# A change to a kernel

A Trainium2 kernel in raw Bass for eight cores. Each change is traced through the code before it is run; then its result is given, and at the end why.

## The reference

~~~python
import jax, jax.numpy as jnp
from jax import lax
import numpy as np
D_MODEL = 4096
BATCH = 4
SEQ = 4096
DEPTH = 1
MEM_LEN = 256
MIX_WIDTH = D_MODEL
GROUP_DIM = 128
CONV_WIDTH = MIX_WIDTH // 2
SCONV_WIDTH = MIX_WIDTH - CONV_WIDTH
N_CONV_GROUPS = CONV_WIDTH // GROUP_DIM
N_SCONV_HEADS = SCONV_WIDTH // GROUP_DIM
IN_WIDTH = 2 * CONV_WIDTH + 3 * SCONV_WIDTH
CONV_KERNEL = 31
SHORT_KERNEL = 3
FFN_KERNEL = 3
D_FF = ((8 * D_MODEL // 3 + 255) // 256) * 256
N_XATTN_HEADS = 4
XATTN_HEAD_DIM = D_MODEL // N_XATTN_HEADS
EPS = 1e-6
kernel_name = "hybrid_conformer_shortconv_xattn_convffn"
def rms_norm(x, g):
    xf = x.astype(jnp.float32)
    y = xf * lax.rsqrt(jnp.mean(xf * xf, axis=-1, keepdims=True) + EPS)
    return (y * g.astype(jnp.float32)).astype(x.dtype)
def group_layer_norm(x, g, b, group):
    shape = x.shape
    xf = x.astype(jnp.float32).reshape(*shape[:-1], shape[-1] // group, group)
    mu = jnp.mean(xf, axis=-1, keepdims=True)
    xc = xf - mu
    var = jnp.mean(xc * xc, axis=-1, keepdims=True)
    y = (xc * lax.rsqrt(var + EPS)).reshape(shape)
    return (y * g.astype(jnp.float32) + b.astype(jnp.float32)).astype(x.dtype)
def causal_dwconv(x, w):
    K = w.shape[0]
    T = x.shape[1]
    xp = jnp.pad(x, ((0, 0), (K - 1, 0), (0, 0)))
    y = xp[:, 0:T, :] * w[0]
    for k in range(1, K):
        y = y + xp[:, k:k + T, :] * w[k]
    return y
def setup_inputs(seed: int = 0) -> dict:
    key = jax.random.key(seed)
    ks = jax.random.split(key, 24)
    def nrm(k, shape, scale):
        return jax.random.normal(k, shape, jnp.float32) * scale
    def gain(k, shape):
        return 1.0 + 0.02 * jax.random.normal(k, shape, jnp.float32)
    L = DEPTH
    return {
        "x": nrm(ks[0], (BATCH, SEQ, D_MODEL), 1.0),
        "mem": nrm(ks[1], (BATCH, MEM_LEN, D_MODEL), 1.0),
        "g_mix": gain(ks[2], (L, D_MODEL)),
        "w_in": nrm(ks[3], (L, D_MODEL, IN_WIDTH), D_MODEL ** -0.5),
        "conv_a_w": nrm(ks[4], (L, CONV_KERNEL, CONV_WIDTH), CONV_KERNEL ** -0.5),
        "conv_a_b": nrm(ks[5], (L, CONV_WIDTH), 0.02),
        "ln_a_g": gain(ks[6], (L, CONV_WIDTH)),
        "ln_a_b": nrm(ks[7], (L, CONV_WIDTH), 0.02),
        "conv_b_w": nrm(ks[8], (L, SHORT_KERNEL, SCONV_WIDTH), SHORT_KERNEL ** -0.5),
        "w_out": nrm(ks[9], (L, MIX_WIDTH, D_MODEL), MIX_WIDTH ** -0.5),
        "g_xattn": gain(ks[10], (L, D_MODEL)),
        "g_mem": gain(ks[11], (D_MODEL,)),
        "w_q": nrm(ks[12], (L, D_MODEL, D_MODEL), D_MODEL ** -0.5),
        "w_k": nrm(ks[13], (L, D_MODEL, D_MODEL), D_MODEL ** -0.5),
        "w_v": nrm(ks[14], (L, D_MODEL, D_MODEL), D_MODEL ** -0.5),
        "w_o": nrm(ks[15], (L, D_MODEL, D_MODEL), D_MODEL ** -0.5),
        "g_ffn": gain(ks[16], (L, D_MODEL)),
        "w_gate": nrm(ks[17], (L, D_MODEL, D_FF), D_MODEL ** -0.5),
        "w_up": nrm(ks[18], (L, D_MODEL, D_FF), D_MODEL ** -0.5),
        "conv_f_w": nrm(ks[19], (L, FFN_KERNEL, D_FF), FFN_KERNEL ** -0.5),
        "w_down": nrm(ks[20], (L, D_FF, D_MODEL), D_FF ** -0.5),
        "g_final": gain(ks[21], (D_MODEL,)),
    }
def reference(x, mem, g_mix, w_in, conv_a_w, conv_a_b, ln_a_g, ln_a_b, conv_b_w,
              w_out, g_xattn, g_mem, w_q, w_k, w_v, w_o, g_ffn, w_gate, w_up,
              conv_f_w, w_down, g_final):
    B, T, D = x.shape
    M = mem.shape[1]
    memn = rms_norm(mem, g_mem)
    splits = [CONV_WIDTH, 2 * CONV_WIDTH, 2 * CONV_WIDTH + SCONV_WIDTH,
              2 * CONV_WIDTH + 2 * SCONV_WIDTH]
    h = x
    for l in range(DEPTH):
        xn = rms_norm(h, g_mix[l])
        proj = xn @ w_in[l]
        a_val, a_gate, b_gate, c_gate, b_h = jnp.split(proj, splits, axis=-1)
        u = a_val * jax.nn.sigmoid(a_gate)
        u = causal_dwconv(u, conv_a_w[l]) + conv_a_b[l]
        u = jax.nn.silu(group_layer_norm(u, ln_a_g[l], ln_a_b[l], GROUP_DIM))
        v = b_gate * causal_dwconv(c_gate * b_h, conv_b_w[l])
        mix = jnp.concatenate([u, v], axis=-1)
        h = h + mix @ w_out[l]
        xn = rms_norm(h, g_xattn[l])
        q = (xn @ w_q[l]).reshape(B, T, N_XATTN_HEADS, XATTN_HEAD_DIM)
        k = (memn @ w_k[l]).reshape(B, M, N_XATTN_HEADS, XATTN_HEAD_DIM)
        vm = (memn @ w_v[l]).reshape(B, M, N_XATTN_HEADS, XATTN_HEAD_DIM)
        s = jnp.einsum('bthd,bmhd->bhtm', q.astype(jnp.float32), k.astype(jnp.float32))
        p = jax.nn.softmax(s * (XATTN_HEAD_DIM ** -0.5), axis=-1).astype(vm.dtype)
        o = jnp.einsum('bhtm,bmhd->bthd', p, vm).reshape(B, T, D)
        h = h + o @ w_o[l]
        xn = rms_norm(h, g_ffn[l])
        g = causal_dwconv(xn @ w_gate[l], conv_f_w[l])
        f = jax.nn.silu(g) * (xn @ w_up[l])
        h = h + f @ w_down[l]
    return rms_norm(h, g_final)
~~~

## The kernel

This version passes the check below. Parts that the changes do not touch are left out, as marked.

~~~python
import numpy as np
from collections import deque
from contextlib import ExitStack
import concourse.bass as bass
import concourse.mybir as mybir
from concourse.bass_utils import run_bass_kernel_spmd
F32 = mybir.dt.float32
BF16 = mybir.dt.bfloat16
ALU = mybir.AluOpType
AF = mybir.ActivationFunctionType
AX = mybir.AxisListType
D = 4096
SEQ = 4096
TOK_CORE = 2048
HALO = 32
HT = 1024
MEM = 256
INW = 10240
DFF = 11008
FC = 86
EPS = 1e-6
NW = 6
AW = 1058
NSLOT = 130
DP = [(0, 16), (16, 16), (32, 12), (44, 16), (60, 16), (76, 10)]
P_GMIX, P_GX, P_GF, P_GFIN, P_GMEM = 0, 32, 64, 96, 128
P_CAW = 160
P_CAB = P_CAW + 16 * 31
P_LNG = P_CAB + 16
P_LNB = P_LNG + 16
P_CBW = P_LNB + 16
P_CFW = P_CBW + 48
P_MASK = P_CFW + FC * 3
P_EPS = P_MASK + 1
NPAR = P_EPS + 1
class T:
    __slots__ = ("name", "w", "r", "dsem", "dcount")
    def __init__(self, name):
        self.name = name
        self.w = None
        self.r = {}
        self.dsem = None
        self.dcount = 0
class Eng:
    def __init__(self, name):
        self.name = name
        self.count = 0
        self.ops = []
        self.waited = {}
class Prog:
    def __init__(self):
        self.engs = {n: Eng(n) for n in ("pe", "act", "dve", "pool", "sp")}
        self.dsems = []
    def _deps(self, eng, reads, writes):
        need = {}
        def add(ev):
            if ev is None:
                return
            sk, v = ev
            if sk == "pe" and eng.name == "pe":
                return
            if eng.waited.get(sk, 0) < v and need.get(sk, 0) < v:
                need[sk] = v
        for t in reads:
# ... lines 65 to 72 left out
    def op(self, en, fn, reads=(), writes=()):
# ... lines 74 to 76 left out
        ev = (en, eng.count)
        eng.ops.append(("op", fn, waits, None))
        for t in reads:
            if t.r.get(ev[0], 0) < ev[1]:
# ... lines 81 to 85 left out
    def dma(self, en, out, in_, semT, reads=(), writes=()):
        eng = self.engs[en]
        waits = self._deps(eng, reads, writes)
        if semT.dsem is None:
            semT.dsem = "d%d" % len(self.dsems)
            self.dsems.append(semT.dsem)
        semT.dcount += 1
        ev = (semT.dsem, 16 * semT.dcount)
        def fn(e):
            i = e.dma_start(out=out, in_=in_)
            return i, i
        eng.ops.append(("dma", fn, waits, semT.dsem))
        for t in reads:
            if t.r.get(ev[0], 0) < ev[1]:
                t.r[ev[0]] = ev[1]
        for t in writes:
            t.w = ev
            t.r = {}
        return ev
    def wait_all(self, en, tiles):
        eng = self.engs[en]
        waits = self._deps(eng, [], tiles)
        eng.ops.append(("wait", None, waits, None))
    def emit(self, nc, es):
        sems = {}
        for n in list(self.engs) + self.dsems:
            sems[n] = es.enter_context(nc.semaphore("s_" + n))
        block = es.enter_context(nc.Block())
        hw = {"pe": block.tensor, "act": block.scalar, "dve": block.vector,
              "pool": block.gpsimd, "sp": block.sync}
        def make(en):
            eng = self.engs[en]
            def body(e):
                for kind, fn, waits, sig in eng.ops:
                    if kind == "wait":
                        for sk, v in waits:
                            e.wait_ge(sems[sk], v)
                        continue
                    if kind == "dma" or len(waits) == 0:
                        for sk, v in waits:
                            e.wait_ge(sems[sk], v)
# ... lines 127 to 140 left out
class BG:
    def __init__(self):
        self.q = deque()
    def add(self, cost, fn):
        self.q.append((cost, fn))
    def run(self, budget):
        while self.q and budget > 0:
            cost, fn = self.q.popleft()
            fn()
            budget -= cost
    def drain(self):
        self.run(1e9)
def build():
    nc = bass.Bass("TRN2", target_bir_lowering=False)
    def din(name, shp):
        return nc.dram_tensor(name, shp, F32, kind="ExternalInput").ap()
    xin = din("xin", [32, 128, HALO + TOK_CORE])
    memin = din("memin", [16, 128, 2 * MEM])
    par_d = din("params", [128, NPAR])
    id_d = din("ident", [128, 128])
    w_in = din("w_in", [80, 128, 4096])
    w_out = din("w_out", [32, 128, 4096])
    w_qt = din("w_q", [4, 16, 128, 2048])
    w_k = din("w_k", [32, 128, 4096])
    w_v = din("w_v", [32, 128, 4096])
    w_o = din("w_o", [4, 16, 128, 2048])
    w_gate = din("w_gate", [FC, 128, 4096])
    w_up = din("w_up", [FC, 128, 4096])
    w_down = din("w_down", [32, 128, FC * 128])
    out_f = nc.dram_tensor("out", [2, 32 * 128 * HT], F32, kind="ExternalOutput").ap()
    out0 = out_f[0].rearrange("(c p t) -> c p t", c=32, p=128)
    out1 = out_f[1].rearrange("(b p t) -> b p t", b=2, p=128)
    def scrd(name, shp, dt):
        return nc.dram_tensor(name, shp, dt, kind="Internal").ap()
    h0_scr = scrd("h0_scr", [32, 128, 64 + HT], F32)
    h1_scr = scrd("h1_scr", [2, 128, 32 * 512], F32)
    hx_scr = scrd("hx_scr", [32, 128, HT], BF16)
    mix_scr = scrd("mix_scr", [32, 128, 2 + TOK_CORE], BF16)
    f0_scr = scrd("f0_scr", [128, FC * HT], BF16)
    f1_scr = scrd("f1_scr", [2, 128, FC * 512], BF16)
    kt_scr = scrd("kt_scr", [4, 128, 8 * MEM], BF16)
    vt_scr = scrd("vt_scr", [4, 128, 8 * MEM], BF16)
    g_scr = scrd("g_scr", [2, 128, 64 * MEM], BF16)
    vw_scr = scrd("vw_scr", [32, 128, 8 * 128], BF16)
    pg = Prog()
    es = ExitStack()
    es.enter_context(nc.allow_low_precision("bf16 matmul operands with fp32 PSUM accumulation"))
    def sb(name, shape, dt):
        return es.enter_context(nc.sbuf_tensor(name, shape, dt))
    NR0 = 32 * (HALO + HT)
    NR1 = 32 * (HT + 2)
    RR = sb("RR", [128, NR0 + NR1], BF16)
    R = [RR[:, 0:NR0].rearrange("p (c t) -> p c t", c=32), RR[:, NR0:NR0 + NR1].rearrange("p (c t) -> p c t", c=32)]
    wsl = [sb("wsl%d" % i, [128, 2048], BF16) for i in range(NW)]
    par = sb("par", [128, NPAR], F32)
    identB = sb("identB", [128, 128], BF16)
    onesB = sb("onesB", [128, 128], BF16)
    onesF = sb("onesF", [128, 128], F32)
    xs0 = sb("st0", [128, HALO + HT], F32)
    st = [xs0[:, 0:HT + 2], sb("st1", [128, HT], F32)[:, :]]
    hst = [sb("hst%d" % i, [128, HT + 2], F32) for i in range(2)]
    uhist = sb("uhist", [128, 16, 30], F32)
    cbhist = sb("cbhist", [128, 16, 2], F32)
    ghist = sb("ghist", [128, FC, 2], F32)
    misc = sb("misc", [128, 2 * HT + 4], BF16)
    arena = sb("arena", [128, 4, AW], F32)
    yc = sb("yc", [128, HT + 2], F32)
    a3f = sb("a3f", [128, 2304], BF16)
    sm = sb("sm", [128, 36], F32)
    ps = es.enter_context(nc.psum_tensor("ps", [128, 8, 512], F32))
    RT = [[T("R%d_%d" % (i, c)) for c in range(32)] for i in range(2)]
    RgT = [[T("Rg%d_%d" % (i, c)) for c in range(8)] for i in range(2)]
    wT = [T("w%d" % i) for i in range(NW)]
    parT, constT = T("par"), T("const")
    stT = [T("st0"), T("st1")]
    hstT = [T("hst0"), T("hst1")]
    uhT = [T("uh%d" % j) for j in range(16)]
    cbhT = [T("cbh%d" % j) for j in range(16)]
    ghT = [T("gh%d" % j) for j in range(FC)]
    kvoT = [T("kvo0"), T("kvo1")]
    arT = [T("ar%d" % i) for i in range(4)]
    ycT = T("yc")
    sqT, mixoT = T("sq"), T("mixo")
    smT = T("sm")
    bkT = [T("bk%d" % i) for i in range(8)]
    hD = [[T("hD%d_%d" % (i, c)) for c in range(32)] for i in range(2)]
    mixD = [[T("mixD%d_%d" % (i, c)) for c in range(32)] for i in range(2)]
    fD = [[T("fD%d_%d" % (i, c)) for c in range(FC)] for i in range(2)]
    ktD = [T("ktD%d" % i) for i in range(32)]
    vtD = [T("vtD%d" % i) for i in range(32)]
    gD = [[T("gD%d_%d" % (i, j)) for j in range(16)] for i in range(4)]
    vwD = [[T("vwD%d_%d" % (i, h)) for h in range(4)] for i in range(16)]
    u_, y_, cb_, sg_ = [arena[:, i, :] for i in range(4)]
    uT, yT, cbT, sgT = arT
    kvo = [misc[:, 0:512], misc[:, 512:1024]]
    sq_ = a3f[:, 0:1056]
    mixo = a3f[:, 1152:2208]
    psf = ps[:, :, :].rearrange("p a b -> p (a b)")
    IN = [(3, 352, 0), (2, 512, 0)]
    ST = [(3, 342, 30), (2, 512, 0)]
    MN = [(2, 512, 32), (2, 512, 0)]
    NST = [HT + 2, HT]
    HB = [0, HT + 2]
    def hap(H, oc):
        if H == 0:
            return h0_scr[oc][:, 62:64 + HT]
        return h1_scr[:, :, oc * 512:(oc + 1) * 512].rearrange("b p t -> p b t")
    def h2(ap, H):
        return ap if H == 0 else ap.rearrange("p (b t) -> p b t", b=2)
    def acc(H):
        if H == 0:
            i = nxt("acc0", 2)
            return [3 * i, 3 * i + 1, 3 * i + 2]
        i = nxt("acc1", 3)
        return [2 * i, 2 * i + 1]
    def av(bk, nb, n):
        return ps[:, bk[0]:bk[0] + nb, 0:n]
    def bT(bk):
        return [bkT[b] for b in bk]
    def v(ap, nb):
        return ap.rearrange("p (b n) -> p b n", b=nb)
    def pc(col):
        return par[:, col:col + 1]
    cnt = {"w": 0, "acc0": 0, "acc1": 0, "kv": 0, "ring": 0, "aux": 0, "tb": 0}
    def nxt(key, n):
        i = cnt.get(key, 0) % n
        cnt[key] = i + 1
        return i
    def act(out, in_, func, reads, writes, **kw):
        def fn(e):
            i = e.activation(out=out, in_=in_, func=func, **kw)
            return i, i
        pg.op("act", fn, reads=reads, writes=writes)
    def tt(out, in0, in1, op, reads, writes):
        def fn(e):
            i = e.tensor_tensor(out=out, in0=in0, in1=in1, op=op)
            return i, i
        pg.op("dve", fn, reads=reads, writes=writes)
    def stt(out, in0, scalar, in1, op0, op1, reads, writes):
        def fn(e):
            i = e.scalar_tensor_tensor(out=out, in0=in0, scalar=scalar, in1=in1, op0=op0, op1=op1)
            return i, i
        pg.op("dve", fn, reads=reads, writes=writes)
    def ts(out, in0, s1, s2, op0, op1, reads, writes):
        def fn(e):
            if s2 is None:
                i = e.tensor_scalar(out=out, in0=in0, scalar1=s1, scalar2=None, op0=op0)
            else:
                i = e.tensor_scalar(out=out, in0=in0, scalar1=s1, scalar2=s2, op0=op0, op1=op1)
            return i, i
        pg.op("dve", fn, reads=reads, writes=writes)
    def recip(out, in_, reads, writes):
        def fn(e):
            i = e.reciprocal(out=out, in_=in_)
            return i, i
        pg.op("dve", fn, reads=reads, writes=writes)
    def mms(lst, reads, writes):
        def fn(e):
            first = last = None
            for (out, lhsT, rhs, s, t) in lst:
                last = e.matmul(out, lhsT=lhsT, rhs=rhs, start=s, stop=t)
                if first is None:
                    first = last
            return first, last
        pg.op("pe", fn, reads=reads, writes=writes)
    def trs(lst, reads, writes):
        def fn(e):
            first = last = None
            for (out, in_, idn) in lst:
                last = e.transpose(out, in_, idn)
                if first is None:
                    first = last
            return first, last
        pg.op("pe", fn, reads=reads, writes=writes)
    def wload(src, n):
        si = nxt("w", NW)
        pg.dma("pool", wsl[si][:, 0:n], src, wT[si], reads=(), writes=(wT[si],))
        return si
    def wload_bf(src, n, dT):
        si = nxt("w", NW)
        pg.dma("pool", wsl[si][:, 0:n], src, wT[si], reads=dT, writes=(wT[si],))
        return si
    def chunk(wd, oc, H, r, geo, k0, nk, bk=None):
        nb, n, base = geo
        bk = acc(H) if bk is None else bk
# ... lines 326 to 339 left out
    def ring(name):
        lst = ring_lists[name]
        for _ in lst:
            rec = lst[nxt("ring_" + name, len(lst))]
            if rec[2].name not in busy:
                busy.add(rec[2].name)
                return rec
        raise RuntimeError("no free buffer")
    def free(rec):
        busy.discard(rec[2].name)
# ... lines 350 to 361 left out
    def f_init(e):
        e.memset(onesB[:, :], 1.0 / 128.0)
        e.memset(cb_[:, 0:32], 0.0)
        i = e.memset(onesF[:, :], 1.0 / 128.0)
        return i, i
    pg.op("dve", f_init, writes=[constT, cbT])
    def rstd_from(psap, psT, dst, dT):
        act(dst, psap, AF.Sqrt, psT + [parT], [dT], bias=pc(P_EPS), scale=1.0 / 32.0)
        recip(dst, dst, [], [dT])
    def inherit(dst, srcs):
        for t in srcs:
            evs = list(t.r.items()) + ([t.w] if t.w is not None else [])
            for sk, val in evs:
                if dst.r.get(sk, 0) < val:
                    dst.r[sk] = val
# ... lines 377 to 414 left out
    def memf(c):
        return R[1][:, c // 2, (c % 2) * 512:(c % 2 + 1) * 512].bitcast(F32)
    def memn(c):
        return R[1][:, 16 + c // 4, (c % 4) * MEM:(c % 4 + 1) * MEM]
    def mem_items(bg):
        def load():
            for g in range(4):
                pg.dma("sp", R[1][:, 4 * g:4 * g + 4, 0:1024].bitcast(F32),
                       memin[4 * g:4 * g + 4].rearrange("c p t -> p c t"), RgT[1][g],
                       writes=RT[1][4 * g:4 * g + 4])
        bg.add(0.1, load)
        def sqs(c):
            act(sq_[:, 0:MEM], memf(c), AF.Square, [RT[1][c // 2]], [sqT])
            mms([(ps[:, 7, 0:MEM], onesB[:, :], sq_[:, 0:MEM], c == 0, c == 31)], [sqT, constT], [bkT[7]])
# ... lines 429 to 431 left out
        def nm(c):
            stt(memn(c), memf(c), pc(P_GMEM + c), st[1][:, 0:MEM],
                ALU.mult, ALU.mult, [RT[1][c // 2], stT[1], parT], [RT[1][16 + c // 4]])
        for c in range(32):
            bg.add(0.45, lambda c=c: nm(c))
    def kv_unit(wd, dstD, dscr, e_):
        bk, bkt = aux_bank()
        dst = ps[:, bk, 0:256]
        for kh in range(2):
            si = wload(wd[e_][:, kh * 2048:(kh + 1) * 2048], 2048)
            mms([(dst, wsl[si][:, kk * 128:(kk + 1) * 128], memn(kh * 16 + kk),
                  kh == 0 and kk == 0, kh == 1 and kk == 15) for kk in range(16)],
                [wT[si]] + RT[1][16 + kh * 4:20 + kh * 4], bkt)
        kb = nxt("kv", 2)
        act(kvo[kb][:, 0:MEM], dst, AF.Copy, bkt, [kvoT[kb]])
        pg.dma("act", dscr[e_ // 8][:, (e_ % 8) * MEM:(e_ % 8 + 1) * MEM], kvo[kb][:, 0:MEM], kvoT[kb],
               reads=(kvoT[kb],), writes=(dstD[e_],))
    def aux_bank():
        i = 6 + nxt("aux", 2)
        return i, [bkT[i]]
    KT = hst[0][:, 0:HT].bitcast(BF16)
    VT = hst[1][:, 0:HT].bitcast(BF16)
    def kt_load(h):
        if h < 4:
            pg.dma("sp", KT, kt_scr[h], hstT[0], reads=ktD[8 * h:8 * h + 8], writes=(hstT[0],))
    def vt_load(h):
        if h < 4:
            pg.dma("sp", VT, vt_scr[h], hstT[1], reads=vtD[8 * h:8 * h + 8], writes=(hstT[1],))
    def g_unit(h, dp):
        bk, bkt = aux_bank()
        si = wload(w_qt[h, dp], 2048)
# ... lines 463 to 475 left out
        si = wload(w_o[h, db], 2048)
# ... lines 477 to 488 left out
    def stat_finish(H, bk=None):
        nb, n, _ = ST[H]
        bk = acc(H) if bk is None else bk
        mms([(ps[:, bk[b], 0:n], onesF[:, :], st[H][:, b * n:(b + 1) * n], True, True) for b in range(nb)],
            [stT[H], constT], bT(bk))
        rstd_from(av(bk, nb, n), bT(bk), v(st[H][:, :], nb), stT[H])
    def xstat_items(bg):
        bufs = {}
        def load(c):
            rec = ring("in")
            pg.dma("sp", rec[0][:, 0:HT], xin[c][:, HALO + HT:HALO + 2 * HT], rec[2], writes=rec[1])
            bufs[c] = rec
# ... lines 501 to 517 left out
    def norm_items(bg, H, gcol, r, srcs, rname, lead=1):
        bufs = {}
        n, base = NST[H], ST[H][2]
        def load(c):
            rec = ring(rname)
            src, dT = srcs(c)
            pg.dma("sp", rec[0][:, 0:n], src, rec[2], reads=dT, writes=rec[1])
            bufs[c] = rec
        def item(c):
            if c == 0:
                for q in range(lead):
                    load(q)
            if c + lead < 32:
                load(c + lead)
            rec = bufs.pop(c)
            free(rec)
            buf, bT_, _ = rec
            stt(R[r][:, c, base:base + n], buf[:, 0:n], pc(gcol + c), st[H][:, :], ALU.mult, ALU.mult,
                bT_ + [stT[H], parT], [RT[r][c]])
        for c in range(32):
            bg.add(1.25, lambda c=c: item(c))
    def load_R(r, scr, dT, H, nk, rbase, c0, n, k0=0):
        out = []
        for g in range((nk + 3) // 4):
            m = min(4, nk - 4 * g)
            def fn(g=g, m=m):
                pg.dma("sp", R[r][:, 4 * g:4 * g + m, rbase:rbase + n],
                       scr[k0 + 4 * g:k0 + 4 * g + m, :, c0:c0 + n].rearrange("c p t -> p c t"),
                       RgT[r][g], reads=dT[H][k0 + 4 * g:k0 + 4 * g + m], writes=RT[r][4 * g:4 * g + m])
            out.append(fn)
        return out
    fT = [T("f%d" % i) for i in range(NSLOT)]
    fsem = [T("fsem%d" % i) for i in range(24)]
    def f_loads(b, k0, k1):
        out = []
        k = k0
        while k < k1:
            s0 = (86 * b + k) % NSLOT
            m = min(8, k1 - k, NSLOT - s0)
            def fn(k=k, s0=s0, m=m):
                if b < 2:
                    g = 86 * b + k
                    src, rd = f0_scr[:, g * 512:(g + m) * 512], fD[0][g // 2:(g + m + 1) // 2]
                else:
                    src, rd = f1_scr[b - 2][:, k * 512:(k + m) * 512], fD[1][k:k + m]
                pg.dma("sp", RR[:, s0 * 512:(s0 + m) * 512], src, fsem[nxt("fsem", 24)], reads=rd,
                       writes=fT[s0:s0 + m])
            out.append(fn)
            k += m
        return out
    def ln_a1(jj, bk=None):
        H = jj // 16
        nb, n, _ = ST[H]
        o = 0 if H == 0 else 2
        bk = acc(H) if bk is None else bk
        mms([(ps[:, bk[b], 0:n], onesF[:, :], y_[:, o + b * n:o + (b + 1) * n], True, True)
             for b in range(nb)], [yT, constT], bT(bk))
        return bk
    def ln_a2(jj, bk):
        H = jj // 16
        nb, n, _ = ST[H]
        o = 0 if H == 0 else 2
        w = nb * n
        tt(v(yc[:, 0:w], nb), v(y_[:, o:o + w], nb), av(bk, nb, n), ALU.subtract, [yT] + bT(bk), [ycT])
        act(sq_[:, 0:w], yc[:, 0:w], AF.Square, [ycT], [sqT])
    def ln_b(jj, bk=None):
        H, j = jj // 16, jj % 16
        nb, n, _ = ST[H]
# ... lines 586 to 595 left out
    def conv_items(cq, j, H):
        w0 = 2 if H else 0
        n = HT if H else HT + 2
        colw = P_CAW + j * 31
        def first():
            ts(y_[:, w0:w0 + n], u_[:, w0:w0 + n], pc(colw), pc(P_CAB + j), ALU.mult, ALU.add, [uT, parT], [yT])
        def tap(k):
            stt(y_[:, w0:w0 + n], u_[:, w0 + k:w0 + k + n], pc(colw + k), y_[:, w0:w0 + n], ALU.mult, ALU.add,
                [uT, parT], [yT])
        cq.add(1.0, first)
        for k in range(1, 31):
            cq.add(1.0, lambda k=k: tap(k))
    cq = BG()
    def mix_group(jj, slot_hook):
        H, j = jj // 16, jj % 16
        ga = IN[H]
        gb_ = ((3, 343, 27), IN[1])[H]
        def wchunk(oc, geo):
            if oc in early and H == 0:
                return early.pop(oc)
            return chunk(w_in, oc, H, H, geo, 0, 32)
        def rs(ap, aT):
            if H == 0:
                tt(ap, ap, xs0[:, HALO + HT - ap.shape[1]:HALO + HT], ALU.mult, [stT[0]], aT)
        nb, n, o = gb_
        W = nb * n
# ... lines 622 to 640 left out
        col = P_CBW + j * 3
# ... lines 642 to 652 left out
        W = nb * n
# ... lines 654 to 674 left out
    def mix_tail(oc):
        if oc == 0:
            ln_b(30, [6, 7])
        if oc < 3:
            cq.run(8)
        elif oc == 3:
            cq.drain()
            ln_a2(31, ln_a1(31, [6, 7]))
        elif oc == 4:
            ln_b(31, [6, 7])
    def res_chunk(H, oc, pv, bks, nb, rec, first, stv, bf=None):
# ... lines 686 to 704 left out
    def xload(H, rname):
        rec = ring(rname)
        def go(oc):
            c0 = 30 + HB[H]
            pg.dma("sp", rec[0][:, 0:NST[H]], xin[oc][:, c0:c0 + NST[H]], rec[2], writes=rec[1])
            return rec
        return go
    def hload(H, oc, rec):
        pg.dma("sp", h2(rec[0][:, 0:NST[H]], H), hap(H, oc), rec[2], reads=(hD[H][oc],), writes=rec[1])
        return rec
    def out_stage0():
        nb, n, _ = ST[0]
        bufs = {}
        for q in range(2):
            bufs[q] = xload(0, "o0")(q)
        for oc in range(32):
            bk = chunk(w_out, oc, 0, 0, ST[0], 0, 32)
            if oc + 2 < 32:
                bufs[oc + 2] = xload(0, "o0")(oc + 2)
            res_chunk(0, oc, av(bk, nb, n), bT(bk), nb, bufs.pop(oc), oc == 0, st[0][:, :],
                      bf=(R[1][:, oc, 0:HT + 2], [RT[1][oc]], None))
            mix_tail(oc)
    XB = [5, 6]
    def out1_units():
        bufs = {}
        def unit(oc):
            if oc == 0:
                bufs[0] = xload(1, "x1")(0)
            if oc + 1 < 32:
                bufs[oc + 1] = xload(1, "x1")(oc + 1)
            bk = chunk(w_out, oc, 1, 1, ST[1], 0, 32, bk=XB)
            res_chunk(1, oc, av(bk, 2, 512), bT(bk), 2, bufs.pop(oc), oc == 0, st[1][:, :],
                      bf=(sq_[:, 0:HT], [sqT], None))
            pg.dma("act", hx_scr[oc], sq_[:, 0:HT], sqT, reads=(sqT,), writes=(hxD[oc],))
        return [lambda oc=oc: unit(oc) for oc in range(32)]
    P_ = a3f
    TW = (114, 128)
    PT_T = ([sqT, mixoT], [sqT])
    def stat_col(H):
        tw = TW[H]
        nt = (9, 8)[H]
        bk, bkt = aux_bank() if H == 0 else (7, [bkT[7]])
        mms([(ps[0:tw, bk, 2 * i:2 * i + 2], st[H][:, i * tw:(i + 1) * tw], onesF[:, 0:2], True, True)
             for i in range(nt)], [stT[H], constT], bkt)
        rc = sm[0:tw, 24:24 + nt]
        act(rc, ps[0:tw, bk, 0:2 * nt].rearrange("p (t u) -> p t u", u=2)[:, :, 0], AF.Sqrt, bkt + [parT], [smT],
            bias=par[0:tw, P_EPS:P_EPS + 1], scale=1.0 / 32.0)
        recip(rc, rc, [], [smT])
        ts(rc, rc, 1.0 / 32.0, None, ALU.mult, None, [], [smT])
# ... lines 754 to 768 left out
        for (dst, src, b_, a_) in ev:
            act(dst, src, AF.Copy, [b_], [a_])
    def s_unit(H, p, tg, b0, mid=None):
# ... lines 772 to 792 left out
        def fm(e):
            i = e.reduce_max(out=sm[0:tw, 0:nt], in_=S3, axis=AX.X)
            return i, i
# ... lines 796 to 804 left out
    NPF = 12
    def pf_rec(i):
        o = (8 + 2 * i) * 1056
        return (RR[:, o:o + 2052].bitcast(F32), RT[0][8 + 2 * i:10 + 2 * i], pfT[i])
    pfT = [T("pf%d" % i) for i in range(NPF)]
    def s_stage0():
        stat_col(0)
        bufs = {i: pf_rec(i) for i in range(NPF)}
        pend = None
        for ui, (p, tg) in enumerate([(p, tg) for p in range(2) for tg in ((0, 3), (3, 3), (6, 3))]):
            s_unit(0, p, tg, 3 * (ui % 2), mid=None if pend is None else (lambda a=pend: t_unit(0, *a)))
            for i in (2 * ui, 2 * ui + 1):
                hload(0, i, bufs[i])
            pend = (p, tg)
        t_unit(0, *pend)
        return bufs
    def pv_mm(H, oc, bk):
        nb, n, _ = ST[H]
        si = wload_bf(vw_scr[oc], 1024, vwD[oc // 2])
        lst = []
        for i in range(8):
            lw = wsl[si][:, i * 128:(i + 1) * 128]
            prow = arena[:, i // 2, :].bitcast(BF16)
            for b in range(nb):
                c0 = (i % 2) * NST[H] + b * n
                lst.append((ps[:, bk[b], 0:n], lw, prow[:, c0:c0 + n], i == 0, i == 7))
        mms(lst, [wT[si]] + arT, bT(bk))
    def pv_stage0(bufs, hook):
        nb, n, _ = ST[0]
        for oc in range(32):
            if 12 <= oc + 3 < 32:
                bufs[oc + 3] = hload(0, oc + 3, ring("att"))
            bk = acc(0)
            pv_mm(0, oc, bk)
            res_chunk(0, oc, av(bk, nb, n), bT(bk), nb, bufs.pop(oc), oc == 0, st[0][:, :],
                      bf=(R[0][:, oc, 30:HT + 32], [RT[0][oc]], pc(P_GF + oc)))
            hook(oc)
        stat_finish(0)
    def att1_units():
        out = []
        st_ = {"pend": None}
        for p in range(2):
            for t0 in range(0, 8, 2):
                def su(p=p, t0=t0):
                    if st_["pend"] is None:
                        stat_col(1)
                    else:
                        t_unit(1, *st_["pend"])
                    s_unit(1, p, (t0, 2), 5)
                    st_["pend"] = (p, (t0, 2))
                out.append(su)
        out.append(lambda: t_unit(1, *st_["pend"]))
        bufs = {}
        def pvu(oc):
            if oc == 0:
                bufs[0] = hload(1, 0, ring("x1"))
            if oc + 1 < 32:
                bufs[oc + 1] = hload(1, oc + 1, ring("x1"))
            pv_mm(1, oc, XB)
            res_chunk(1, oc, av(XB, 2, 512), bT(XB), 2, bufs.pop(oc), oc == 0, st[1][:, :],
                      bf=(R[1][:, oc, 0:HT], [RT[1][oc]], pc(P_GF + oc)))
        for oc in range(32):
            out.append(lambda oc=oc: pvu(oc))
        out.append(lambda: stat_finish(1, XB))
        return out
    GB = [(cb_, [cbT]), (u_, [uT])]
    GC = [(yc[:, 0:HT], [ycT]), (y_[:, 0:HT], [yT])]
    MO = [(sq_[:, 0:HT], sqT), (mixo[:, 0:HT], mixoT)]
    mif = misc[:, :].bitcast(F32)
    def gu_stage(H, hook):
        for fc in range(FC):
            if H == 0:
                gb, gbT, gc, gcT, mo, moT = yc, [ycT], mif[:, 0:HT], kvoT, mixo[:, 0:HT], mixoT
                bg_, bu_ = [0, 1, 2], [3, 4]
            else:
                (gb, gbT), (gc, gcT), (mo, moT) = GB[fc % 2], GC[fc % 2], MO[fc % 2]
                bg_ = bu_ = None
            nb, n, _ = ST[H]
            bk = chunk(w_gate, fc, H, H, ST[H], 0, 32, bk=bg_)
            if H == 0:
                tt(v(gb[:, 0:HT + 2], nb), v(st[0][:, :], nb), av(bk, nb, n), ALU.mult, [stT[0]] + bT(bk), gbT)
                act(gb[:, 0:2], gb[:, 0:2], AF.Identity, [parT], gbT, scale=pc(P_MASK))
                act(ghist[:, fc, :], gb[:, HT:HT + 2], AF.Copy, gbT, [ghT[fc]])
            else:
                act(gb[:, 0:2], ghist[:, fc, :], AF.Copy, [ghT[fc]], gbT)
                tt(v(gb[:, 2:2 + HT], nb), v(st[1][:, :], nb), av(bk, nb, n), ALU.mult, [stT[1]] + bT(bk), gbT)
            col = P_CFW + fc * 3
            ts(gc, gb[:, 0:HT], pc(col), None, ALU.mult, None, gbT + [parT], gcT)
            for k in (1, 2):
                stt(gc, gb[:, k:k + HT], pc(col + k), gc, ALU.mult, ALU.add, gbT + [parT], gcT)
            act(gc, gc, AF.Silu, [], gcT)
            tt(gc, gc, st[H][:, (2 - 2 * H):(2 - 2 * H) + HT], ALU.mult, [stT[H]], gcT)
            bk = chunk(w_up, fc, H, H, MN[H], 0, 32, bk=bu_)
            tt(v(mo, 2), v(gc, 2), av(bk, 2, 512), ALU.mult, gcT + bT(bk), [moT])
            if H == 0:
                pg.dma("sp", f0_scr[:, fc * HT:(fc + 1) * HT], mo, moT, reads=(moT,), writes=(fD[H][fc],))
            else:
                pg.dma("sp", f1_scr[:, :, fc * 512:(fc + 1) * 512].rearrange("b p t -> p b t"), v(mo, 2), moT,
                       reads=(moT,), writes=(fD[H][fc],))
            hook(fc)
    outT = [T("o%d" % c) for c in range(32)]
    keepb = []
    for i in range(22):
        s0 = 84 + 2 * i
        keepb.append((RR[:, s0 * 512:(s0 + 2) * 512].bitcast(F32), fT[s0:s0 + 2], T("kp%d" % i)))
    for i in range(10):
        t = T("kq%d" % i)
        src = yc[:, (i - 8) * 512:(i - 7) * 512] if i >= 8 else arena[:, i // 2, (i % 2) * 512:(i % 2 + 1) * 512]
        keepb.append((src, [t], t))
    def piece_mm(bk, b, oc, k0, m, wk, first, last):
        si = wload(w_down[oc][:, wk * 128:(wk + m) * 128], m * 128)
        lst, rd = [], []
        for kk in range(m):
            k = k0 + kk
            for q in range(len(bk)):
                sl = (86 * b + k * len(bk) + q) % NSLOT
                rd.append(fT[sl])
                lst.append((ps[:, bk[q], :], wsl[si][:, kk * 128:(kk + 1) * 128], RR[:, sl * 512:(sl + 1) * 512],
                            first and kk == 0, last and kk == m - 1))
        mms(lst, [wT[si]] + rd, bT(bk))
    DPB = [[(0, 16), (16, 6), (22, 16), (38, 5)], [(0, 16), (16, 16), (32, 12), (44, 16), (60, 16), (76, 10)]]
    def dn_mm(b, oc, banks, head):
        pcs = DPB[b // 2]
        cut = len(pcs) // 2
        if oc not in banks:
            if b < 2:
                i = nxt("dnp", 4)
                banks[oc] = [2 * i, 2 * i + 1]
            else:
                banks[oc] = [nxt("dnb", 8)]
        for i, (k0, m) in enumerate(pcs):
            if head is None or (i < cut) == head:
                piece_mm(banks[oc], b, oc, k0, m, k0 + (43 * b if b < 2 else 0), i == 0, i == len(pcs) - 1)
    def stat_rows(banks, stv, svT):
        nb = len(banks)
        mms([(ps[:, banks[q], :], onesF[:, :], stv[:, q * 512:(q + 1) * 512], True, True) for q in range(nb)],
            [svT, constT], bT(banks))
        rstd_from(av(banks, nb, 512), bT(banks), v(stv, nb), svT)
    def sq_acc(o, oT, pv, bks, stv, svT, first, nb):
        if first:
            act(stv, o, AF.Square, oT, [svT])
        else:
            act(pv, v(o, nb), AF.Square, oT, bks)
            tt(v(stv, nb), v(stv, nb), pv, ALU.add, bks, [svT])
    def dn_half0(b):
        NF = 3
        stv, svT = st[0][:, 0:HT], stT[0]
        bufs, banks = {}, {}
        def load(oc):
            rec = ring("big")
            pg.dma("sp", rec[0][:, 0:HT], h0_scr[oc][:, 64:64 + HT], rec[2], reads=(hD[0][oc],), writes=rec[1])
            bufs[oc] = rec
        for q in range(3):
            load(q)
        for fn in f_loads(b, 66 if b == 0 else 44, 86):
            fn()
        for oc in range(NF):
            dn_mm(b, oc, banks, True)
        nl = f_loads(b + 1, 0, 44)
        for oc in range(32):
            dn_mm(b, oc, banks, False if oc < NF else None)
            if oc + 3 < 32:
                load(oc + 3)
            bk = banks[oc]
            rec = bufs.pop(oc)
            free(rec)
            o, oT = rec[0][:, 0:HT], rec[1]
            pv = av(bk, 2, 512)
            tt(v(o, 2), v(o, 2), pv, ALU.add, bT(bk), oT)
            pg.dma("act", h0_scr[oc][:, 64:64 + HT], o, rec[2], reads=oT, writes=(hD[0][oc],))
            if b == 1:
                sq_acc(o, oT, pv, bT(bk), stv, svT, oc == 0, 2)
            if nl and oc >= NF and oc % 3 == 0:
                nl.pop(0)()
        if b == 1:
            i = nxt("dnp", 4)
            stat_rows([2 * i, 2 * i + 1], stv, svT)
    def dn_half1(b, bg):
        last = b == 3
        NF = 5
        stv, svT = st[1][:, (b - 2) * 512:(b - 1) * 512], st1T[b - 2]
        bufs, banks = {}, {}
        rname = "dn" if last else "big"
        hs = h1_scr[b - 2]
        def load(i):
            rec = ring(rname)
            pg.dma("sp", rec[0][:, 0:HT], hs[:, i * HT:(i + 1) * HT], rec[2], reads=hD[1][2 * i:2 * i + 2],
                   writes=rec[1])
            bufs[i] = rec
        load(0)
        for fn in f_loads(b, 44, 86):
            fn()
        for oc in range(NF):
            dn_mm(b, oc, banks, True)
        nl = f_loads(b + 1, 0, 44) if b == 2 else []
        for oc in range(32):
            dn_mm(b, oc, banks, False if oc < NF else None)
            i, q = oc // 2, oc % 2
            if q == 0 and i + 1 < 16:
                load(i + 1)
            bk = banks[oc]
            rec = bufs[i]
            src = rec[0][:, q * 512:(q + 1) * 512]
            pv = ps[:, bk[0]:bk[0] + 1, :]
            o, oT = (keepb[oc][0], keepb[oc][1]) if last else (src, rec[1])
            tt(v(o, 1), v(src, 1), pv, ALU.add, bT(bk) + rec[1], oT)
            sq_acc(o, oT, pv, bT(bk), stv, svT, oc == 0, 1)
            if q == 1:
                free(rec)
                if not last:
                    pg.dma("act", hs[:, i * HT:(i + 1) * HT], rec[0][:, 0:HT], rec[2], reads=rec[1],
                           writes=hD[1][2 * i:2 * i + 2])
            if nl and oc >= NF and oc % 3 == 0:
                nl.pop(0)()
            if oc % 4 != 3:
                bg.run(1.0)
        if last:
            bg.drain()
        stat_rows([nxt("dnb", 8)], stv, svT)
        if last:
            for c in range(32):
# ... lines 1026 to 1032 left out
        def fin():
            rc, dst, muls = bufs.pop(0)
            free(rc)
            for (sl, gcol, sv, sT) in muls:
                o = rc[0][:, sl:sl + sv.shape[1]]
                stt(o, o, pc(gcol), sv, ALU.mult, ALU.mult, [sT, parT], rc[1])
            t = T("of")
            allout.append(t)
            pg.dma("sp", dst, rc[0][:, 0:HT], rc[2], reads=rc[1], writes=(t,))
        def item(i):
            src, dT, dst, muls = lst[i]
            if bufs:
                fin()
            rec = ring(rname())
            pg.dma("sp", rec[0][:, 0:HT], src, rec[2], reads=dT, writes=rec[1])
            bufs.append((rec, dst, muls))
            if i == len(lst) - 1:
                fin()
# ... lines 1051 to 1056 left out
    xstat_items(bgs)
    norm_items(bgn, 1, P_GMIX, 1, lambda c: (xin[c][:, HALO + HT:HALO + 2 * HT], []), "in")
    kvs = [(w_k, ktD, kt_scr, e_) for e_ in range(32)] + [(w_v, vtD, vt_scr, e_) for e_ in range(32)]
    def hook0(s):
        if s < 8:
            bg0.run(7.0)
        elif s < 50:
            bg0.drain()
            if kvs:
                kv_unit(*kvs.pop(0))
            if kvs and s % 2 == 0:
                kv_unit(*kvs.pop(0))
            bgs.run(1.3)
        else:
            while kvs:
                kv_unit(*kvs.pop(0))
            bgs.drain()
            bgn.run(3.0 if s % 5 == 4 else 1.3)
# ... lines 1075 to 1082 left out
    hxD = [T("hx%d" % c) for c in range(32)]
    ld = load_R(0, mix_scr, mixD, 0, 32, 30, 0, HT + 2)
    def hook1(s):
        for _ in range(2 if s % 3 < 2 else 1):
            if gvw:
                f, h, i = gvw.pop(0)
                f(h, i)
        if s >= 40 and s % 4 == 0 and ld:
            ld.pop(0)()
    for jj in range(16, 32):
        mix_group(jj, hook1)
    while gvw:
        f, h, i = gvw.pop(0)
        f(h, i)
    while ld:
        ld.pop(0)()
    out_stage0()
    pre = s_stage0()
    ld = load_R(1, mix_scr, mixD, 1, 32, 0, HT + 2, HT)
    def hook_pv(oc):
        if oc >= 16 and oc % 2 == 0 and ld:
            ld.pop(0)()
    pv_stage0(pre, hook_pv)
    o1, a1 = out1_units(), att1_units()
    ldx = load_R(1, hx_scr, [None, hxD], 1, 32, 0, 0, HT)
    def hook_gu(fc):
        if fc >= 2 and o1:
            o1.pop(0)()
            if not o1:
                for fn in ldx:
                    fn()
        elif fc >= 37 and a1:
            a1.pop(0)()
    gu_stage(0, hook_gu)
    assert not o1 and not a1
    for sl in range(66):
        inherit(fT[sl], RT[0][sl * 512 // 1056:(sl * 512 + 511) // 1056 + 1])
    ld = f_loads(0, 0, 66)
    def hookg(fc):
        if fc >= 20 and fc % 4 == 0 and ld:
            ld.pop(0)()
    gu_stage(1, hookg)
    for sl in range(66, NSLOT):
        q0 = (sl - 66) * 512
        inherit(fT[sl], RT[1][q0 // 1026:(q0 + 511) // 1026 + 1])
    bgf = BG()
    dn_half0(0)
    dn_half0(1)
    for t in st1T:
        inherit(t, [stT[1]])
    ring_lists["dn"] = e_hst + [e_mi]
    rn = ["big"]
    fin_items(bgf, [(h0_scr[c][:, 64:64 + HT], [hD[0][c]], out0[c], [(0, P_GFIN + c, st[0][:, 0:HT], stT[0])])
                    for c in range(32)], lambda: rn[0])
    dn_half1(2, bgf)
    for i in range(10):
        inherit(keepb[22 + i][2], [ycT if i >= 8 else arT[i // 2]])
    rn[0] = "dn"
    fin_items(bgf, [(h1_scr[0][:, i * HT:(i + 1) * HT], hD[1][2 * i:2 * i + 2], out1[0][:, i * HT:(i + 1) * HT],
                     [(q * 512, P_GFIN + 2 * i + q, st[1][:, 0:512], st1T[0]) for q in range(2)])
                    for i in range(16)], lambda: rn[0])
    dn_half1(3, bgf)
    pg.wait_all("sp", hstT + [ycT] + kvoT + arT + outT + allout + hD[1] + hD[0])
    pg.emit(nc, es)
    es.close()
    return nc
def pack_params(inp, half):
    P = np.zeros((128, NPAR), np.float32)
    def pm(v):
        return np.ascontiguousarray(v.reshape(-1, 128).T)
    P[:, P_GMIX:P_GMIX + 32] = pm(inp["g_mix"][0])
    P[:, P_GX:P_GX + 32] = pm(inp["g_xattn"][0])
    P[:, P_GF:P_GF + 32] = pm(inp["g_ffn"][0])
    P[:, P_GFIN:P_GFIN + 32] = pm(inp["g_final"])
    P[:, P_GMEM:P_GMEM + 32] = pm(inp["g_mem"])
# ... lines 1158 to 1164 left out
    cfw = inp["conv_f_w"][0]
    P[:, P_CFW:P_CFW + FC * 3] = cfw.reshape(3, FC, 128).transpose(2, 1, 0).reshape(128, FC * 3)
    P[:, P_MASK] = float(half)
    P[:, P_EPS] = EPS
    return P
def tiles(w):
    k, n = w.shape
    v = w.reshape(k // 128, 128, n // 128, 128).transpose(2, 1, 0, 3)
    return np.ascontiguousarray(v).reshape(n // 128, 128, k)
def unpack(o):
    o = o.reshape(2, D * HT)
    h0 = o[0].reshape(D, HT).T
    h1 = o[1].reshape(2, 128, 32, 512).transpose(0, 3, 2, 1).reshape(HT, D)
    return np.concatenate([h0, h1], 0)
_NC_CACHE = {}
def make_in_maps(inp, ncores=8):
    x = np.asarray(inp["x"], np.float32)
    mem = np.asarray(inp["mem"], np.float32)
    raw = {k: np.asarray(inp[k], np.float32)[0] for k in
           ("w_in", "w_out", "w_q", "w_k", "w_v", "w_o", "w_gate", "w_up", "w_down")}
    wts = {k: tiles(raw[k]) for k in ("w_in", "w_out", "w_k", "w_v", "w_gate", "w_up", "w_down")}
    q = raw["w_q"].reshape(16, 2, 128, 4, 8, 128).transpose(3, 0, 5, 1, 4, 2)
    wts["w_q"] = np.ascontiguousarray(q).reshape(4, 16, 128, 2048)
# ... lines 1188 to 1206 left out
def kernel(**inputs):
    key = "full"
    if key not in _NC_CACHE:
        _NC_CACHE[key] = build()
    nc = _NC_CACHE[key]
    maps = make_in_maps(inputs, 8)
    res = run_bass_kernel_spmd(nc, maps, core_ids=list(range(8)))
    out = np.zeros((4, SEQ, D), np.float32)
    for c in range(8):
        b, half = c // 2, c % 2
        out[b, half * TOK_CORE:(half + 1) * TOK_CORE] = unpack(np.asarray(res.results[c]["out"]))
    return out
~~~

## The check

Each version is built for the chip and then run in the instruction-level simulator with its race detector on. The run must end, and the outputs must be finite and agree with the reference within bounds. A version can fail by a data race, a semaphore race, a deadlock, NaN or inf, wrong values, a read of memory that it has not written, or a refusal by the build. The simulator fills memory that was never written with NaN and refuses most reads of bytes that still belong to an earlier tile.

## Change 1, to the kernel above

~~~diff
--- before.py
+++ after.py
@@ -174,6 +174,7 @@
         return nc.dram_tensor(name, shp, dt, kind="Internal").ap()
     h0_scr = scrd("h0_scr", [32, 128, 64 + HT], F32)
     h1_scr = scrd("h1_scr", [2, 128, 32 * 512], F32)
+    wd_scr = scrd("wd_scr", [32, 128, FC * 128], BF16)
     hx_scr = scrd("hx_scr", [32, 128, HT], BF16)
     mix_scr = scrd("mix_scr", [32, 128, 2 + TOK_CORE], BF16)
     f0_scr = scrd("f0_scr", [128, FC * HT], BF16)
@@ -902,6 +903,104 @@
                 pg.dma("sp", f1_scr[:, :, fc * 512:(fc + 1) * 512].rearrange("b p t -> p b t"), v(mo, 2), moT,
                        reads=(moT,), writes=(fD[H][fc],))
             hook(fc)
+    WS = [(wsl[i][:, :], wT[i], wT[i]) for i in range(NW)] + \
+         [(arena[:, i, :].bitcast(BF16)[:, 0:2048], arT[i], T("wa%d" % i)) for i in range(4)]
+    XT = [[T("x%d_%d" % (i, g)) for g in range(4)] for i in range(4)]
+    s2T, s3T, c1T, c2T = T("s2"), T("s3"), T("c1"), T("c2")
+    def gu_fast(H, hook):
+        r0 = [RR[:, i * 8192:(i + 1) * 8192].rearrange("p (c t) -> p c t", c=16) for i in range(4)]
+        B = [[R[1][:, 16 * i:16 * i + 16, 512 * j:512 * j + 512] for j in range(2)] for i in range(2)]
+        for i in range(4):
+            for g in range(4):
+                q0 = i * 8192 + g * 2048
+                inherit(XT[i][g], RT[0][q0 // 1056:(q0 + 2047) // 1056 + 1])
+        for t in (s2T, s3T):
+            inherit(t, [hstT[0]])
+        for t in (c1T, c2T):
+            inherit(t, [hstT[1]])
+        lo, hi = RT[1][0:16], RT[1][16:32]
+        def xsum(dst, dT, a, b, op):
+            for g in range(4):
+                q = slice(4 * g, 4 * g + 4)
+                tt(dst[:, q, :], a[:, q, :], b[:, q, :], op, lo[q] + hi[q], dT(g))
+        xs = {1: (r0[2], lambda g: [XT[2][g]], B[0][0], B[1][1], ALU.add),
+              3: (r0[0], lambda g: [XT[0][g]], B[0][1], B[1][1], ALU.subtract),
+              4: (r0[1], lambda g: [XT[1][g]], B[1][0], B[0][0], ALU.subtract),
+              7: (r0[3], lambda g: [XT[3][g]], B[1][0], B[1][1], ALU.add),
+              6: (B[0][1], lambda g: lo[4 * g:4 * g + 4], B[0][0], B[0][1], ALU.add)}
+        xop = {1: (r0[2], XT[2]), 3: (r0[0], XT[0]), 4: (r0[1], XT[1]), 7: (r0[3], XT[3]),
+               6: (B[0][1], lo), 2: (B[0][0], lo), 5: (B[1][1], hi)}
+        s2, s3 = hst[0][:, 0:512], hst[0][:, 512:1024]
+        c21, c22 = hst[1][:, 0:512], hst[1][:, 512:1024]
+        cu = hst[1][:, 0:1024]
+        gb, gc = yc, mif[:, 0:HT]
+        rsv = st[1][:, 0:HT]
+        def ld(src):
+            w, wt, ws = WS[nxt("w10", 10)]
+            pg.dma("pool", w, src, ws, writes=(wt,))
+            return w, wt
+        def comb(a, b, op):
+            w, wt, _ = WS[nxt("w10", 10)]
+            tt(w, a[0], b[0], op, [a[1], b[1]], [wt])
+            return w, wt
+        def post(f):
+            g1, g2 = gb[:, 2:514], gb[:, 514:1026]
+            mo, moT = MO[f % 2]
+            act(gb[:, 0:2], ghist[:, f, :], AF.Copy, [ghT[f]], [ycT])
+            tt(g2, s3, ps[:, 5, :], ALU.add, [s3T, bkT[5]], [ycT])
+            tt(c21, s2, ps[:, 4, :], ALU.add, [s2T, bkT[4]], [c1T])
+            tt(s2, s3, s2, ALU.subtract, [s3T], [s2T])
+            tt(s2, s2, ps[:, 1, :], ALU.add, [bkT[1]], [s2T])
+            tt(s3, c21, g2, ALU.subtract, [c1T, ycT], [s3T])
+            tt(s3, s3, s2, ALU.add, [s2T], [s3T])
+            tt(g1, s3, ps[:, 7, :], ALU.add, [s3T, bkT[7]], [ycT])
+            tt(c22, s2, ps[:, 6, :], ALU.add, [s2T, bkT[6]], [c2T])
+            tt(gb[:, 2:1026], gb[:, 2:1026], rsv, ALU.mult, [stT[1]], [ycT])
+            col = P_CFW + f * 3
+            ts(gc, gb[:, 0:HT], pc(col), None, ALU.mult, None, [ycT, parT], kvoT)
+            for k in (1, 2):
+                stt(gc, gb[:, k:k + HT], pc(col + k), gc, ALU.mult, ALU.add, [ycT, parT], kvoT)
+            act(gc, gc, AF.Silu, [], kvoT)
+            tt(cu, cu, rsv, ALU.mult, [stT[1]], [c1T, c2T])
+            tt(mo, gc, cu, ALU.mult, kvoT + [c1T, c2T], [moT])
+            pg.dma("sp", f1_scr[:, :, f * 512:(f + 1) * 512].rearrange("b p t -> p b t"), v(mo, 2), moT,
+                   reads=(moT,), writes=(fD[1][f],))
+            hook(f)
+        for fc in range(FC + 1):
+            if fc < FC:
+                if fc == 0:
+                    xsum(*xs[3])
+                    xsum(*xs[4])
+                a11 = ld(w_gate[fc][:, 0:2048])
+                a22 = ld(w_up[fc][:, 2048:4096])
+                w1 = comb(a11, a22, ALU.add)
+                if fc == 0:
+                    xsum(*xs[1])
+                a12 = ld(w_gate[fc][:, 2048:4096])
+                w5 = comb(a11, a12, ALU.add)
+                w7 = comb(a12, a22, ALU.subtract)
+                if fc == 0:
+                    xsum(*xs[7])
+                a21 = ld(w_up[fc][:, 0:2048])
+                w2 = comb(a21, a22, ALU.add)
+                w6 = comb(a21, a11, ALU.subtract)
+                if fc == 0:
+                    xsum(*xs[6])
+                for m, (w, wt) in ((3, a11), (4, a22), (1, w1), (5, w5), (7, w7), (2, w2), (6, w6)):
+                    xo, xt = xop[m]
+                    for g in range(4):
+                        rd = [xt[g]] if len(xt) == 4 else xt[4 * g:4 * g + 4]
+                        mms([(ps[:, m, :], w[:, k * 128:(k + 1) * 128], xo[:, k, :], k == 0, k == 15)
+                             for k in range(4 * g, 4 * g + 4)], [wt] + rd, [bkT[m]])
+            if fc > 0:
+                post(fc - 1)
+            if fc < FC:
+                act(s3, ps[:, 3, :], AF.Copy, [bkT[3]], [s3T])
+                act(s2, ps[:, 2, :], AF.Copy, [bkT[2]], [s2T])
+        for t in (s2T, s3T):
+            inherit(hstT[0], [t])
+        for t in (c1T, c2T):
+            inherit(hstT[1], [t])
     outT = [T("o%d" % c) for c in range(32)]
     keepb = []
     for i in range(22):
@@ -911,8 +1010,16 @@
         t = T("kq%d" % i)
         src = yc[:, (i - 8) * 512:(i - 7) * 512] if i >= 8 else arena[:, i // 2, (i % 2) * 512:(i % 2 + 1) * 512]
         keepb.append((src, [t], t))
+    wdD = [[] for _ in range(32)]
+    wdS = [T("wds%d" % i) for i in range(NW)]
     def piece_mm(bk, b, oc, k0, m, wk, first, last):
-        si = wload(w_down[oc][:, wk * 128:(wk + m) * 128], m * 128)
+        if b < 2:
+            si = wload(w_down[oc][:, wk * 128:(wk + m) * 128], m * 128)
+            wdD[oc].append(T("wd"))
+            pg.dma("act", wd_scr[oc][:, wk * 128:(wk + m) * 128], wsl[si][:, 0:m * 128], wdS[si], reads=(wT[si],),
+                   writes=(wdD[oc][-1],))
+        else:
+            si = wload_bf(wd_scr[oc][:, wk * 128:(wk + m) * 128], m * 128, wdD[oc])
         lst, rd = [], []
         for kk in range(m):
             k = k0 + kk
@@ -956,7 +1063,7 @@
             bufs[oc] = rec
         for q in range(3):
             load(q)
-        for fn in f_loads(b, 66 if b == 0 else 44, 86):
+        for fn in f_loads(b, 0 if b == 0 else 44, 86):
             fn()
         for oc in range(NF):
             dn_mm(b, oc, banks, True)
@@ -1115,16 +1222,15 @@
             a1.pop(0)()
     gu_stage(0, hook_gu)
     assert not o1 and not a1
-    for sl in range(66):
-        inherit(fT[sl], RT[0][sl * 512 // 1056:(sl * 512 + 511) // 1056 + 1])
-    ld = f_loads(0, 0, 66)
-    def hookg(fc):
-        if fc >= 20 and fc % 4 == 0 and ld:
-            ld.pop(0)()
-    gu_stage(1, hookg)
-    for sl in range(66, NSLOT):
-        q0 = (sl - 66) * 512
-        inherit(fT[sl], RT[1][q0 // 1026:(q0 + 511) // 1026 + 1])
+    gu_fast(1, lambda fc: None)
+    for sl in range(NSLOT):
+        if sl < 64:
+            inherit(fT[sl], [XT[sl // 16][(sl % 16) // 4]])
+        elif sl < 66:
+            inherit(fT[sl], [RT[0][31]])
+        else:
+            q0 = (sl - 66) * 512
+            inherit(fT[sl], RT[1][q0 // 1026:(q0 + 511) // 1026 + 1])
     bgf = BG()
     dn_half0(0)
     dn_half0(1)
~~~

### Trace

1. The diff, hunk by hunk.
- New DRAM scratch `wd_scr` [32,128,11008] BF16.
- New `WS` (six `wsl` slots plus four arena rows seen as BF16), tags `XT`, `s2T`, `s3T`, `c1T`, `c2T`, and `gu_fast`. It uses RR columns 0 to 32767, R[1], hst, yc, misc, st[1] and PSUM banks 1 to 7.
- `piece_mm`: for b < 2 it also stores each weight piece to `wd_scr` on the act queue. For b >= 2 it reads the pieces back.
- `dn_half0`: for b == 0 the f loads start at 0 instead of 66.
- The driver replaces `gu_stage(1, hookg)` and its early f loads with `gu_fast`, and rebuilds the `fT` inheritance.

2. Is `wd_scr` fully written before it is read? `DPB[0]` is (0,16),(16,6),(22,16),(38,5), which covers 0..42 for b=0. With `43 * b` it covers 43..85 for b=1, so each oc has eight tags in `wdD[oc]`. For b=2 the read is `wload_bf(wd_scr[oc]..., wdD[oc])`, which lists all eight as reads. The bytes are written and waited for.

3. Can `wdS[si]` have two DMAs in flight? The store has `reads=(wT[si],)`, and `dma` records its event in `wT[si].r`. The next `wload` into that slot lists `wT[si]` as a write; the lines of `_deps` that walk reads and writes are left out, but `t.r` is kept for exactly that. The next store on `wdS[si]` reads that newly loaded slot and so waits for it. The stores on one semaphore are chained.

4. Buffer extents. `r0[3]` ends at 4*8192 = 32768, below NR0 = 33792. An arena row is 1058 fp32, or 2116 BF16, and 2048 are taken. `B` slices reach column 1024 of 1026. `cu` is 1024 of hst's 1026. `gb[:, 2:1026]` ends exactly at yc's width. `mif[:, 0:HT]` takes 1024 of 1026. No new SBUF tensor appears.

5. Inheritance into the reused memory. XT[0][0] covers columns 0..2047 and inherits RT[0][0:2]. XT[3][3] covers 30720..32767 and inherits RT[0][29:32], since 32767//1056 = 31. The attention units number 8+1+32+1 = 42 and run at fc 37..78, so R[1] and the arena are finished by program order, and their tags are waited on. After `gu_fast`, slot 63 takes XT[3][3], and slots 64 and 65 (32768..33791) take RT[0][31]. The moved f loads come after these inherits.

6. The in-place operand. `xs[6]` writes B[0][1] = B00 + B01. `xs[3]`, the only other user of the original B01, is issued first on the same vector stream, and both use `lo` tags. Products 2 and 5 use B[0][0] and B[1][1], which stay unchanged. Each vector instruction has at most one PSUM operand, such as `tt(g2, s3, ps[:, 5, :], ...)`, in line with the Trainium skill's PSUM page.

7. The algebra. With A11, A12 as the gate halves along K and A21, A22 as the up halves, the products are M3 = A11(B01-B11), M4 = A22(B10-B00), M1 = (A11+A22)(B00+B11), M5 = (A11+A12)B11, M7 = (A12-A22)(B10+B11), M2 = (A21+A22)B00 and M6 = (A21-A11)(B00+B01). `post` gives g2 = M3+M5, c21 = M2+M4, s2 = M1-M2+M3, g1 = M1+M4-M5+M7 and c22 = s2+M6. The formulas are right, provided all seven M belong to one f.

8. Do they? Running the loop by hand:
- fc=0: the `for m` loop issues matmuls into banks 3,4,1,5,7,2,6. `if fc > 0` is false. Then `act(s3, ps[:, 3, :], ...)` and `act(s2, ps[:, 2, :], ...)` save M3(0) and M2(0). Banks 1,4,5,6,7 still hold M(0), unread.
- fc=1: `if fc < FC` comes first. All seven groups are issued again into the same banks with `k == 0` as start, so they overwrite M1(0), M4(0), M5(0), M6(0) and M7(0). Only afterwards does `post(fc - 1)` = post(0) run.
- post(0) reads s3 = M3(0) and s2 = M2(0), but `ps[:, 5, :]` is M5(1), `ps[:, 4, :]` is M4(1), and likewise for banks 1, 7 and 6.

9. Could the dependency tracking put post(0) before the second matmuls? `pg.op` appends at the call, and an event is the count at that point. `post(0)` lists `bkT[5]` as a read after mms(1) has set its `w`, so the vector engine waits for M5(1). For banks 1,4,5,6,7 no reader of M(0) was ever registered, so nothing holds PE back. The stale mix is therefore enforced on every schedule, and no race is reported: the order is fixed, merely the wrong one. Nothing is deferred, because `hook` is an empty lambda and `post` is called directly.

10. A middle trip, fc=43: post(42) combines M2(42), M3(42) with five products of column block 43. The last trip, fc=86, issues no matmuls, so post(85) reads banks of 85 with s2, s3 of 85 and is right. Thus 85 of 86 f blocks are wrong for the second 1024 tokens of every core.

11. How large is the error? g2(0) = M3(0)+M5(1). M5(1) uses unrelated weight columns, so the cancellation that makes C12 = A11·B01 + A12·B11 is lost. Gate and up are both wrong by about their own size. They enter `f1_scr`, then `w_down`, then `h1_scr` and the second half of the output. The values stay finite: Silu and products of ordinary magnitudes, with every operand written.

12. Remaining places, briefly. `w10` rotates 10 slots with 9 takes per trip. Each reuse is of a slot whose readers were issued earlier and are tagged, so waits point backwards in program order and form no cycle. The act-queue stores likewise wait only on earlier loads. Ten more DMA semaphores appear (`wa` 4, `wds` 6). The total cannot be formed, because ring definitions are left out, but the printed groups stay below the 256 on the core, of which some are reserved. `ghist` for each f was written in `gu_stage(0)`.

13. Weighing. The new scratch, the reused memory and the waits hold on the printed lines. The fault is the place of `post(fc - 1)` behind the matmuls of fc while five products live only in single PSUM banks. It is certain on every schedule and silent to the race detector. The forecast is finite but wrong values in the second token half of each core.

Verdict before the run: it gives wrong values (chance of passing: 3 in 100).

### Result

The version gave wrong values.

~~~text
output 0 (4, 4096, 4096): relative error 6.177e-01 (under 2e-2 is asked for); farthest at (0, 3613, 569): -2.698768377304077 for 2.8119027614593506
~~~

## Trying a fix

Step 8 found this fault. The relative error 6.177e-01 is its stale mix, and the farthest point, token 3613, lies in a core's second 1024 tokens, the half that `gu_fast` computes. The repair must read banks 1, 4, 5, 6 and 7 before the next matmuls are issued.

~~~diff
--- before.py
+++ after.py
@@ -987,4 +987,6 @@
                 if fc == 0:
                     xsum(*xs[6])
+                if fc > 0:
+                    post(fc - 1)
                 for m, (w, wt) in ((3, a11), (4, a22), (1, w1), (5, w5), (7, w7), (2, w2), (6, w6)):
                     xo, xt = xop[m]
@@ -993,5 +995,5 @@
                         mms([(ps[:, m, :], w[:, k * 128:(k + 1) * 128], xo[:, k, :], k == 0, k == 15)
                              for k in range(4 * g, 4 * g + 4)], [wt] + rd, [bkT[m]])
-            if fc > 0:
+            if fc == FC:
                 post(fc - 1)
             if fc < FC:
~~~

Each `post(fc - 1)` now reads all seven products of its own block, and its reads of `bkT` hold back the next matmuls. The last trip still posts block 85. Waits still point backwards in program order, and no memory or semaphore is added. The residual risks are the rounding of the BF16 sums and a fault in ring or dependency lines left out; both look small. Chance of passing: 92 in 100.

The patched version passed the check.

The patched version passed, so the sums agree within bounds once each block is consumed before its banks are rewritten; it was not run on a chip. The patch cures the fault and keeps the change whole. Of the next block's products only product 3, issued first and into a bank already copied out, need not wait for `post`; product 2's bank is copied out too, but its matmuls are queued behind products that must wait. The combinations are still queued ahead of `post`. No printed loop besides `gu_fast` shows the same slip.

## Why change 1 failed

The rule comes from the kernel's code: tags order accesses as they are queued, and cannot know which generation of a bank a reader meant. A read queued after the overwrite is made to wait for the overwrite.

Before the change, `gu_stage` queued the `tt` that reads a chunk's banks before the next `chunk`, so each result had its reader registered before the banks came round again.

A chip would have been wrong too (not run): the waits enforce the same order, and by the Trainium skill's PSUM page a group's first matmul overwrites the data.

The trace in hindsight. Step 8 decided it, by running trips 0 and 1 by hand; step 9 showed that the wrong order is enforced and no race arises. Recounts agree: nine takes of `w10` per trip (four loads, five combinations), attention units at fc 37 to 78, eight tags in `wdD[oc]`, ten new DMA semaphores, the Strassen sums. Step 3 rested in part on the left-out lines of `_deps`, and step 12's total on unseen ring definitions. The patched version keeps the `wd_scr` round trip, the reused memory and the in-place sum, which settles those doubts for the check, not for a chip.

To carry over. When a loop is pipelined so that iteration n's results are consumed in trip n+1, list every buffer that carries them and check that the consumer is queued before the next write that overwrites that buffer, in whichever trip it comes. Tag tracking orders a late read behind the overwrite without any race report.
